# A change to a kernel

A Trainium2 kernel in raw Bass. Each change is traced through the code before it is run; then its result is given, and at the end why.

## The inputs

From the reference program:

~~~python
D_MODEL = 1024
BATCH = 1
SEQ = 512
DEPTH = 1
N_META = 16
BLOCK = 128
META_PAD = BLOCK - N_META
HEAD_DIM = 64
SB_HEADS = (D_MODEL // 2) // HEAD_DIM
RWKV_HEADS = (D_MODEL // 2) // HEAD_DIM
SB_WIDTH = SB_HEADS * HEAD_DIM
RWKV_WIDTH = RWKV_HEADS * HEAD_DIM
MIX_WIDTH = SB_WIDTH + RWKV_WIDTH
D_FF = 2816
W_LORA = 32
A_LORA = 32
G_LORA = 96
N_RWKV_COLS = 3 * RWKV_WIDTH + W_LORA + A_LORA + G_LORA
IN_COLS = 3 * SB_WIDTH + N_RWKV_COLS
RMS_EPS = 1e-6
LNX_EPS = 64e-5
GRID_W = 64
A_HEADS = 4
B_HEADS = 8
NA_ROWS_MAX = 8
NA_COLS = 16
C_HEADS = 8
C_KV_HEADS = 2
WINDOW = 128
T5_BUCKETS = 32
T5_MAX_DIST = 128
N_BRANCH = 3
BRANCH_W = 512
A_COLS = 3 * A_HEADS * 2 * HEAD_DIM
B_COLS = 3 * B_HEADS * HEAD_DIM
C_COLS = (C_HEADS + 2 * C_KV_HEADS) * HEAD_DIM
IN_COLS_2 = A_COLS + B_COLS + C_COLS
EPS = 1e-6
NEG = -1e30
_drawn_inputs = setup_inputs
def setup_inputs(seed=0):
    out = dict(first_inputs(seed))
    for name, value in second_inputs(seed + 1).items():
        if name != "x":
            out[name + "_2"] = value
    return out
def setup_inputs(seed=0):
    import zlib
    import numpy as np
    out = dict(_drawn_inputs(seed))
    spreads = {}
    factors = {'ffn1_norm': 4.651,
     'mix_norm': 2.909,
     'rwkv_w_up': 3.522,
     'rwkv_k_k': 20.167,
     'rwkv_k_a': 2.77,
     'rwkv_lnx_w': 21.291,
     'rwkv_lnx_b': 21.362,
     'ffn2_norm': 6.824,
     'lambda_q2_2': 4.614,
     'lambda_k2_2': 175.288,
     'subln_gain_2': 2.885,
     'sink_logits_2': 66.333,
     'norm_ffn2_2': 3.049}
    for name, (base, spread) in spreads.items():
        noise = np.random.default_rng([zlib.crc32(name.encode()), seed]).standard_normal(out[name].shape)
        drawn = base * np.exp(spread * noise) if base else spread * noise
        out[name] = __import__('jax').numpy.asarray(drawn.astype(out[name].dtype))
    for name, factor in factors.items():
        out[name] = (out[name] * factor).astype(out[name].dtype)
    return out
~~~

## The kernel

This version passes the check below. Parts that the changes do not touch are left out, as marked.

~~~python
import itertools
import math
from contextlib import ExitStack
import numpy as np
import concourse.bass as bass
from concourse import mybir
F32 = mybir.dt.float32
F32R = mybir.dt.float32r
ALU = mybir.AluOpType
ACT = mybir.ActivationFunctionType
AX = mybir.AxisListType
D = 1024
DT = D // 128
NM, SEQ = 16, 512
L = NM + SEQ
HALF = L // 2
DFF = 2816
FT = DFF // 128
HD = 64
# ... lines 20 to 27 left out
TOK = [(0, NM)] + [(NM + 128 * i, 128) for i in range(SEQ // 128)]
FULL, REAL = "all tokens", "real tokens"
NR, NSPLIT = 4, 3
SLOT = 1024
NREL = L + SEQ - 1
FRONT = CH - NM
LP = FRONT + L
VECS = {}
def _vec_columns():
    at = 0
# ... lines 38 to 95 left out
def weight_plan(dram):
# ... lines 97 to 119 left out
    some("w_out_2", DT)
    swiglu("ffn2_gate_2", "ffn2_up_2", "ffn2_down_2")
    return plan
def unit_places(dram):
    return {name: i for i, (name, _) in enumerate(weight_plan(dram))}
SEMAPHORES = (
    ["load", "cst", "eps", "small", "gate_up", "rows", "stored"]
    + [f"x{k}" for k in range(DT)] + [f"w_in{i}" for i in range(NR)]
    + ["w_hi", "w_lo", "w_used",
# ... lines 129 to 139 left out
GOES_ON = {"m1": ("lora", 8), "m2": ("knorm", 5), "gated": ("rkb", 4), "a_z": ("sb_z", 24),
# ... lines 141 to 143 left out
           "yh": ("kroot", 1), "over": ("kn", 1), "srec": ("lw", 0), "nt1": ("ran", 4), "nt2": ("am", 4),
           "fin": ("kp", 4), "a_sum": ("sb_scan", 8), "vr_sum": ("sb_diff", 8),
           "a_y": ("rk", 4), "a_den": ("chi", 4), "a_inv": ("rho", 4), "a_scl": ("bonus", 4),
           "a_nl": ("guard", 1), "vr_inv": ("rec", 1), "yl": ("ends", 4),
           "g_scaled": ("nb", 9), "g_prod": ("xc", 9), "g_sum": ("t1", 9), "m_lo": ("rs", 9),
# ... lines 149 to 153 left out
        self.engine, self.sems, self.passed = engine, sems, {}
    def wait_ge(self, name, value):
        if value > self.passed.get(name, 0):
            self.passed[name] = value
            self.engine.wait_ge(self.sems[name], value + GOES_ON.get(name, ("", 0))[1])
def taken_in_turn(takes, slots):
    at = {}
    for i, (name, _) in enumerate(takes):
        at[name] = (i % slots, takes[i - slots][1] if i >= slots else ("load", 0))
    return at
ROOTS = [2, 4, 5, 8, 7, 10, 11, 12]
FFN = [(FULL, "ffn1_gate", "ffn1_up", "ffn1_down", 0, 0), (REAL, "ffn2_gate", "ffn2_up", "ffn2_down", 2, 2),
       (FULL, "ffn1_gate_2", "ffn1_up_2", "ffn1_down_2", 3, 4),
       (REAL, "ffn2_gate_2", "ffn2_up_2", "ffn2_down_2", 6, 6)]
ROWS_OF_GRID = "all tokens, halves of whole rows"
# ... lines 169 to 177 stand in the diff
def mixer_order(units, engine):
    return [(units[r - late], step) for r in range(len(units) + 5) for late, step in STEPS[engine]
            if 0 <= r - late < len(units)]
def mixer_counts(units):
    count, made = {}, {}
    def event(name, *keys):
        made[name] = made.get(name, 0) + 1
        for key in keys:
            count[name, key] = made[name]
    for u, step in mixer_order(units, "PE"):
        kind, h, i = u
        heads = kind in ("a", "b", "c")
        if step == "scores" and kind == "a":
            event("a_z", (u, 0))
        if step == "scores" and heads:
# ... lines 193 to 197 left out
    for u, step in mixer_order(units, "ACT"):
        kind, h, i = u
# ... lines 200 to 210 left out
        if step == "yh" and kind in ("b", "c") and i == 3:
            event("yh", (4 if kind == "b" else 8) + h)
    for u, step in mixer_order(units, "DVE"):
        kind, h, i = u
        if step == "out" and kind == "a":
            event("a_y", u)
# ... lines 217 to 233 left out
        if step == "yl" and kind in ("b", "c") and i == 3:
            event("yl", (4 if kind == "b" else 8) + h)
    return count
def build(nc, dram, out):
    ctx = ExitStack()
    with ctx:
        S = {name: ctx.enter_context(nc.semaphore("s_" + name)) for name in SEMAPHORES}
        S.update({name: S[old] for name, (old, _) in GOES_ON.items()})
# ... lines 242 to 244 left out
        def place(name, at, *shape, dtype=F32):
            n = -(-int(np.prod(shape)) // 8) * 8
            assert at % 8 == 0 and at + n <= total_cols, (name, at, n, total_cols)
            while name in names:
                name += "_"
            names.add(name)
            t = nc.alloc_sbuf_tensor_at(name, [128, *shape], dtype, offset=base + 4 * at)
            return t[tuple(slice(None) for _ in range(len(shape) + 1))], at + n
        X, at = place("X", 0, DT, L)
        WR, at = place("WR", at, NR, SLOT)
        WH, at = place("WH", at, NSPLIT, SLOT, dtype=F32R)
        WL, at = place("WL", at, NSPLIT, SLOT, dtype=F32R)
        CST, at = place("CST", at, NCONST)
        VEC, at = place("VEC", at, NVEC)
        RT, at = place("RT", at, L)
        TMP, at = place("TMP", at, 4, L)
        SM, at = place("SM", at, 64)
        ENDS, at = place("ENDS", at, 4, 1 + SEQ // CH)
# ... lines 263 to 265 left out
        NHI, at = place("NHI", at, DT, L, dtype=F32R)
        NLO, at = place("NLO", at, DT, L, dtype=F32R)
        FREE = at
        ACC_2, _ = place("ACC_2", total_cols // 8 * 8 - 2 * L, L)
        ACC, _ = place("ACC", (total_cols - L) // 8 * 8, L)
        HH, at = place("HH", FREE, FT, L, dtype=F32R)
        HL, at = place("HL", at, FT, L, dtype=F32R)
        META, at = place("META", at, 2, DT, NM)
        FOLD, at = place("FOLD", at, 24)
        assert at <= total_cols // 8 * 8 - 2 * L
        PS = ctx.enter_context(nc.psum_tensor("PS", [128, 8, 512], F32))
        bias_rows = nc.dram_tensor("bias_rows", [2, 12, NREL], F32).ap()
        Y, KEEP = place("Y", FREE, DT, L)
        QK, at = place("QK", KEEP, 8, L)
        V, at = place("V", at, 5, 512)
        AT_RKV = at
        GAP = AT_RKV - KEEP
        CHANNELS, at = place("CHANNELS", KEEP, GAP + 12 * LP)
        RKV = CHANNELS[:, GAP:].rearrange("p (a n) -> p a n", a=12)
        WA, at = place("WA", at, L)
        XG, AFTER_XG = place("XG", at, L)
        RAW, _ = place("RAW", AFTER_XG, 2, L + 1)
        LORA, _ = place("LORA", AFTER_XG + 4 * L, 2, 512)
        KEEPS, at = place("KEEPS", AT_N, 4, 1344)
        PROD, at = place("PROD", at, 1344)
        RENEW, at = place("RENEW", at, 1344)
        assert at <= FREE
        AFTER, _ = place("AFTER", AFTER_XG, 1792)
        TURNED = [TMP.rearrange("p a n -> p (a n)")[:, 0:1792], AFTER]
        KAPPA, BETA = (CHANNELS[:, 4 * LP * i:4 * LP * (i + 1)].rearrange("p (a n) -> p a n", a=4) for i in range(2))
        LORA_G, at = place("LORA_G", KEEP + 8 * LP, 512)
        ST, at = place("ST", at, 2, 4, HD)
        assert at <= AT_RKV
        BOTH = CHANNELS[:, 0:2 * GAP].rearrange("p (w n) -> p w n", w=2)
        KROOT, _ = place("KROOT", AFTER_XG + 4 * L + 1024, HALF)
        BONUS, AFTER_BONUS = place("BONUS", AFTER_XG, 4, L)
        DEC, at = place("DEC", AT_N, 4, L)
        T, at = place("T", at, 12, L)
        assert at <= FREE
# ... lines 305 to 324 left out
        at = chunk_home(0, AT_N, None)
        at = chunk_home(1, at, None)
        at = chunk_home(2, at, 0)
        assert at <= FREE
        at = chunk_home(3, AFTER_BONUS, 768)
        assert at <= (total_cols - L) // 8 * 8
        RS, SA = (flat_tmp[:, 1536 + 256 * i:1792 + 256 * i].rearrange("p (a n) -> p a n", a=4) for i in range(2))
        STT, _ = place("STT", KEEP + 8 * LP + 1024, 4, HD)
        CEN, at = place("CEN", AFTER_BONUS, 4, L)
        HROOT, _ = place("HROOT", at, 128)
        YHI, _ = place("YHI", KEEP, DT, L, dtype=F32R)
        YLO, _ = place("YLO", AT_RKV, DT, L, dtype=F32R)
        QK2, at = place("QK2", FREE, 22, L)
        VA, at = place("VA", at, 5, 512)
        VB, at = place("VB", at, 5, 512)
        VC, AFTER_V = place("VC", at, 5, 128)
        ROWS, at = place("ROWS", AFTER_V, 2, NREL)
        HOT, at = place("HOT", at, NREL)
        TAB, at = place("TAB", at, 12)
        WIN, at = place("WIN", at, NREL)
        YL, at = place("YL", AFTER_V, 8, SEQ, dtype=F32R)
        VT, _ = place("VT", AFTER_V + 8 * SEQ - 64, 4, L)
        OA, at = place("OA", at, 16, 128)
        VMB, at = place("VMB", at, 6, 128)
        STAT, at = place("STAT", at, 6, 5, 2)
        NSINK, at = place("NSINK", at, NH)
        NORMS, at = place("NORMS", at, 4, 16)
        SQUARED, at = place("SQUARED", at, 128)
        assert at <= total_cols
        flat = TMP.rearrange("p a n -> p (a n)")
        VBO = flat[:, 0:1536].rearrange("p (a n) -> p a n", a=3)
        YH, at = place("YH", FREE, 12, SEQ, dtype=F32R)
        MH, at = place("MH", at, DT, SEQ, dtype=F32R)
        ML, at = place("ML", at, DT, SEQ, dtype=F32R)
        YL_C, at = place("YL_C", at, 4, SEQ, dtype=F32R)
        assert at <= AFTER_V
        P, at = place("P", AT_N, 6, L)
        PT, at = place("PT", at, 2, 896)
        HANK, at = place("HANK", at, 2, 912)
        BIAS, at = place("BIAS", at, 3, 544)
        assert at <= FREE
        SINK = SM[:, 8:16]
        def cst(name, rows=128, cols=128):
            return CST[0:rows, CONSTS[name]:CONSTS[name] + cols]
        def vec(name, i=0, lo=0, hi=128):
            return VEC[lo:hi, VECS[name] + i:VECS[name] + i + 1]
        def pcols(pair, R, lo=0, hi=128):
            return PS[lo:hi, 2 * pair:2 * pair + 2, 0:HALF] if R is FULL else PS[lo:hi, 2 * pair, 0:SEQ]
        def tcols(t, R):
            return t.rearrange("p (a b) -> p a b", a=2) if R is FULL else t[:, NM:L]
        def v2(t):
            return t.rearrange("p (a b) -> p a b", a=2)
        def two(pair):
            return PS[:, 2 * pair:2 * pair + 2, 0:HALF]
        def spans(pair, R):
# ... lines 380 to 383 left out
            return [(PS[:, 2 * pair, 0:SEQ], NM, L)]
# ... lines 385 to 430 left out
        takes += [(("w_out_2", m), ("w_added", DT + m + 1)) for m in range(DT)]
# ... lines 432 to 442 left out
        for m in range(DT):
            takes += [(("g", m, 0), ("g_sum", 2 * m + 1)), (("g", m, 1), ("g_sum", 2 * m + 2)),
                      (("g", m, 2), ("m_lo", m + 1))]
# ... lines 446 to 451 left out
        units = mixer_units()
        count = mixer_counts(units)
        heads_of = [u for u in units if u[0] in ("a", "b", "c")]
        place_of = {u: k for k, u in enumerate(heads_of)}
        def ahead(u, n):
            k = place_of[u] - n
# ... lines 458 to 462 left out
        def pe_product(e, q, pair_name, parts, halves, R, done, ready=None):
            pair, free = pair_of[pair_name]
            q.wait_ge(*free)
            kt, total = 0, sum(n for _, n in parts)
# ... lines 467 to 494 left out
        def pe_spread(e, q, s, R):
            pair, _ = pair_of["root", s]
# ... lines 497 to 502 left out
        def act_root(e, q, s, R):
            pair, _ = pair_of["root", s]
# ... lines 505 to 509 left out
        def act_spread(e, q, s, R):
            pair, _ = pair_of["root", s]
            q.wait_ge("spread", s + 1)
            e.activation(RT[:, NM:L], PS[:, 2 * pair, 0:SEQ], ACT.Copy).then_inc(S["rt"], 1)
            if R is FULL:
                e.activation(RT[:, 0:NM], PS[:, 2 * pair + 1, 0:NM], ACT.Copy).then_inc(S["rt"], 1)
# ... lines 516 to 519 left out
        def act_split(e, q, i):
            if i < len(plan):
                w = plan[i][1].shape[1]
                q.wait_ge(f"w_in{i % NR}", 16 * (i // NR + 1))
                q.wait_ge("w_used", i - NSPLIT + 1)
                e.activation(WH[:, i % NSPLIT, 0:w], WR[:, i % NR, 0:w], ACT.Copy).then_inc(S["w_hi"], 1)
        def dve_split(e, q, i):
            if i < len(plan):
                w = plan[i][1].shape[1]
                q.wait_ge("w_hi", i + 1)
                e.tensor_tensor(WL[:, i % NSPLIT, 0:w], WR[:, i % NR, 0:w],
                                WH[:, i % NSPLIT, 0:w].bitcast(F32), ALU.subtract).then_inc(S["w_lo"], 1)
# ... lines 532 to 539 left out
        def pool_squares(e, q, s, R):
            for k in range(1, DT):
                slot, _ = tmp_of["sq", s, k]
# ... lines 543 to 546 left out
        def act_gained(e, q, gain, k, R):
            hi, x = tcols(NHI[:, k, :], R), tcols(X[:, k, :], R)
            e.activation(hi, x, ACT.Copy, scale=vec(gain, k)).then_inc(S["n_hi"], 1)
        def dve_gained(e, q, ng, gain, k, R):
            hi, lo, x = (tcols(t[:, k, :], R) for t in (NHI, NLO, X))
            q.wait_ge("n_hi", DT * ng + k + 1)
            e.scalar_tensor_tensor(out=lo, in0=x, scalar=vec(gain, k), in1=hi.bitcast(F32), op0=ALU.mult,
                                   op1=ALU.subtract).then_inc(S["n_lo"], 1)
# ... lines 555 to 558 left out
        def act_to_meta(e, q, m):
            e.activation(NHI[:, m, NM:L], X[:, m, NM:L], ACT.Copy, scale=GAINS[:, m:m + 1]).then_inc(S["n_hi"], 1)
# ... lines 561 to 566 left out
            if m == 0:
                q.wait_ge("meta_gain", 1)
                e.activation(NHI[:, :, 0:NM], META[:, 0], ACT.Copy).then_inc(S["meta_hi"], 1)
                e.activation(META[:, 1], X[:, :, 0:NM], ACT.Square).then_inc(S["meta_sq"], 1)
        def dve_to_meta(e, q, m):
# ... lines 572 to 576 left out
            e.scalar_tensor_tensor(out=NLO[:, m, NM:L], in0=X[:, m, NM:L], scalar=GAINS[:, m:m + 1],
                                   in1=NHI[:, m, NM:L].bitcast(F32), op0=ALU.mult, op1=ALU.subtract).then_inc(S["n_lo"], 1)
            if m == 1:
                q.wait_ge("meta_hi", 1)
                e.tensor_tensor(NLO[:, :, 0:NM], META[:, 0], NHI[:, :, 0:NM].bitcast(F32),
                                ALU.subtract).then_inc(S["meta_lo"], 1)
# ... lines 583 to 585 left out
        def pool_to_meta(e, q):
            for k in range(1, DT):
                for s, dst in ((3, ACC), (4, ACC_2)):
                    done = 21 + 2 * k - 4 + s
                    slot, _ = tmp_of["sq", s, k]
# ... lines 591 to 593 left out
        def pe_two_roots(e, q):
            _, free = pair_of["root", 4]
# ... lines 596 to 627 left out
        def act_folded_spread(e, q):
            q.wait_ge("spread", 4)
            e.activation(RT[:, NM:L], PS[:, 2 * TWO_PAIR, 0:SEQ], ACT.Copy).then_inc(S["rt"], 1)
            e.activation(RT[:, 0:NM], PS[:, 2 * TWO_PAIR + 1, 0:NM], ACT.Copy).then_inc(S["rt"], 1)
# ... lines 632 to 639 left out
        def act_old_spread(e, q):
            q.wait_ge("spread", 5)
            e.activation(ACC_2[:, NM:L], PS[:, 2 * pair_of["root", 3][0], 0:SEQ], ACT.Copy).then_inc(S["rt"], 1)
        def pe_ffn(e, q, f):
            R, gate, up, down, ng, s = FFN[f]
            for m in range(FT):
                if m == 0 and f == 2:
                    q.wait_ge("meta_lo", 1)
                pe_product(e, q, ("gate", f, m), [((gate, m), DT)], norm_halves, R, "w_used",
# ... lines 649 to 655 left out
                pe_product(e, q, ("up", f, m), [((up, m), DT)], norm_halves, R, "w_used")
# ... lines 657 to 660 left out
            for m in range(DT):
                pe_product(e, q, ("down", f, m), [((down, m, a), (min(a + SLOT, DFF) - a) // 128) for a in DOWN],
                           lambda k: (HH[:, k, :], HL[:, k, :]), R, "w_used",
                           (lambda k: ("h_lo", FT * f + k + 1)) if m == 0 else None)
        def act_ffn(e, q, f, after):
            R, gate, up, down, ng, s = FFN[f]
            for m in range(FT):
                slot, _ = tmp_of["h", f, m]
                tt = tcols(TMP[:, slot, :], R)
# ... lines 670 to 682 left out
                e.activation(tt, tt, ACT.Silu).then_inc(S["silu"], 1)
                q.wait_ge("h2", FT * f + m + 1)
                e.activation(tcols(HH[:, m, :], R), tt, ACT.Copy).then_inc(S["h_hi"], 1)
# ... lines 686 to 690 left out
        def dve_ffn(e, q, f, after):
            R, gate, up, down, ng, s = FFN[f]
            for m in range(FT):
                slot, free = tmp_of["h", f, m]
                tt = tcols(TMP[:, slot, :], R)
# ... lines 696 to 702 left out
                q.wait_ge("w_used", U[gate, m] + 1)
                q.wait_ge("rt", ROOTS[s])
                q.wait_ge(*free)
                e.tensor_tensor(tt, pcols(pair_of["gate", f, m][0], R), tcols(RT, R),
                                ALU.mult).then_inc(S["scaled"], 1)
                q.wait_ge("silu", done)
                q.wait_ge("w_used", U[up, m] + 1)
                e.tensor_tensor(tt, tt, pcols(pair_of["up", f, m][0], R), ALU.mult).then_inc(S["h1"], 1)
                q.wait_ge("h1", done)
                e.tensor_tensor(tt, tt, tcols(RT, R), ALU.mult).then_inc(S["h2"], 1)
                q.wait_ge("h_hi", done)
                e.tensor_tensor(tcols(HL[:, m, :], R), tt, tcols(HH[:, m, :], R).bitcast(F32),
                                ALU.subtract).then_inc(S["h_lo"], 1)
# ... lines 716 to 719 left out
            for m in range(DT):
                for a in DOWN:
                    dve_split(e, q, U[down, m, a] + 2)
                q.wait_ge("w_used", U[down, m, DOWN[-1]] + 1)
# ... lines 724 to 737 left out
        def pe_values(e, q, name, cols):
            per = SLOT // cols
            taken = [pair_of[name, x] for x in range(3)]
            for _, free in taken:
                q.wait_ge(*free)
            for u in range(DT // per):
# ... lines 744 to 754 left out
                last.then_inc(S["w_used"], 1)
        def act_values(e, q, name, cols, dst, s, done):
            units = DT // (SLOT // cols)
            for u in range(units):
                act_split(e, q, U[name, u] + 2)
            q.wait_ge("w_used", U[name, units - 1] + 1)
            q.wait_ge("rt", ROOTS[s])
            for t, (a, n) in enumerate(TOK):
                pair, _ = pair_of[name, t // 2]
                e.activation(dst[0:n, t, :], PS[0:n, 2 * pair + t % 2, 0:cols], ACT.Copy,
                             scale=RCOL[0:n, t:t + 1]).then_inc(S[done], 1)
        def dve_head(e, q, name, sem, i, dst, by, s):
            q.wait_ge("w_used", U[name] + 1)
# ... lines 768 to 770 left out
        def dve_grid_head(e, q, name, i, at, by):
            pair, _ = pair_of["head", "qk2", i]
            q.wait_ge("w_used", U[name] + 1)
# ... lines 774 to 780 left out
        def pe_project_1(e, q):
            for i, name in enumerate(heads_1):
                pe_product(e, q, ("head", "qk", i), [(name, DT)], norm_halves, FULL, "w_used",
# ... lines 784 to 789 left out
            for i, name in enumerate(shift_1):
                pe_product(e, q, ("shift", i), [(name, DT)], norm_halves, FULL, "w_used")
# ... lines 792 to 801 left out
        def dve_project_1(e, q):
# ... lines 803 to 812 left out
            for i, name in enumerate(shift_1):
# ... lines 814 to 821 left out
                q.wait_ge("w_used", U[name] + 1)
# ... lines 823 to 828 left out
                e.tensor_tensor(TMP[0:rows, slot, :], RAW[0:rows, r, 0:L], RAW[0:rows, r, 1:L + 1],
                                ALU.subtract).then_inc(S["sh_diff"], 1)
# ... lines 831 to 841 left out
        for kind, p in ("z", 0), ("z", 1), ("t", 0), ("z", 2), ("v", 0), ("t", 1), ("z", 3), ("v", 1), ("t", 2), ("v", 2), ("t", 3), ("v", 3):
            parts = {"z": [(x, 0) for x in range(3)], "t": [(x, y) for x in range(2) for y in range(4)], "v": [(0, 0)]}
            sb_order += [(kind, p, x, y) for x, y in parts[kind]]
        def pe_breaking(e, q):
# ... lines 846 to 848 left out
            for kind, p, x, y in sb_order:
# ... lines 850 to 872 left out
                if kind == "v":
                    q.wait_ge("sb_pt", 8 * p + 8)
                    q.wait_ge("sb_copy", p)
                    pieces = [(NM, 0, 0, 0, SEQ)]
                    for j in range(4):
                        pieces += [(127, j + 1, sb_place[j], 128 * j, 128)]
                        if j < 3:
                            pieces += [(128, j + 1, sb_place[j] + 128, 128 * j + 128, SEQ - 128 * j - 128)]
# ... lines 881 to 887 left out
        def act_breaking(e, q):
# ... lines 889 to 891 left out
            for kind, p, x, y in sb_order:
# ... lines 893 to 900 left out
                if kind == "t":
# ... lines 902 to 906 left out
                    e.activation(TURNED[x][0:rows, at:at + w], PS[0:rows, 4 + n % 3, 0:w],
                                 ACT.Copy).then_inc(S["sb_pt"], 1)
        def dve_breaking(e, q):
            q.wait_ge("sb_ends", 5)
            def copied(p):
                q.wait_ge("sb_val", p + 1)
                e.tensor_copy(Y[:, p, NM:L], PS[:, 7, 0:SEQ]).then_inc(S["sb_copy"], 1)
            for h in range(NH):
# ... lines 915 to 922 left out
                e.tensor_tensor(KEEPS[:, h % 4, 0:1343], PROD[:, 1:1344], PROD[:, 0:1343],
                                ALU.subtract).then_inc(S["sb_diff"], 1)
            copied(2)
            copied(3)
        def pool_breaking(e, q):
            q.wait_ge("w_used", U["in_wag", 1] + 1)
# ... lines 929 to 1199 left out
        def act_rwkv(e, q):
            for c, k in mixed_order:
                NB, XC, TU, BCV, LT, PM, VH = chunk_homes[c % 4]
                if k == 1:
                    for g in range(2):
# ... lines 1205 to 1208 left out
                        e.activation(at, PS[:, chunk_bank["tr", c, g][0], 0:512 - 256 * g],
                                     ACT.Copy).then_inc(S["bcv"], 1)
                if k == 2:
                    q.wait_ge("xv", c + 1)
                    q.wait_ge("rs", c - 3)
                    e.activation(VH, four(chunk_bank["xv", c][0]), ACT.Copy).then_inc(S["vh"], 1)
                if 3 <= k < 13 and k % 2 == 1:
                    x = (k - 3) // 2
                    q.wait_ge("half", pm_at[c, x])
                    e.activation(PM, four(chunk_bank["half", c, x][0]), ACT.Copy).then_inc(S["pm"], 1)
                if k == 14:
                    q.wait_ge("solved", c + 1)
                    q.wait_ge("outs", c - 1)
                    e.activation(SA, four(chunk_bank["solve", c][0]), ACT.Copy, scale=-1.0).then_inc(S["sa"], 1)
                if k == 15 and c > 0:
                    t0 = NM + CH * (c - 1)
                    q.wait_ge("outs", c)
                    e.activation(Y[:, 4:8, t0:t0 + CH], four(chunk_bank["outs", c][0]), ACT.Copy).then_inc(S["yb"], 1)
# ... lines 1227 to 1263 left out
                    e.tensor_tensor(STT, four(chunk_bank["update", c][0]), ST[:, c % 2], ALU.add).then_inc(S["grown"], 1)
# ... lines 1265 to 1327 left out
        def act_head_norm(e, q):
# ... lines 1329 to 1333 left out
            for c in range(4):
                e.activation(CEN[:, c, NM:L], PS[:, CEN_BANK[c], :], ACT.Copy, scale=vec("lnx_w", c)).then_inc(S["mean"], 1)
            q.wait_ge("m2", 1)
            e.activation(HROOT, PS[:, SUM_BANK, 0:128], ACT.Sqrt, bias=EPSV[:, 1:2], scale=1.0 / HD).then_inc(S["sdev"], 1)
            for c in range(4):
                q.wait_ge("fin", c + 1)
                e.activation(YHI[:, 4 + c, NM:L], Y[:, 4 + c, NM:L], ACT.Copy).then_inc(S["y_hi"], 1)
        def dve_head_norm(e, q):
# ... lines 1342 to 1344 left out
            for k in range(4):
                e.tensor_copy(YHI[:, k, NM:L], Y[:, k, NM:L]).then_inc(S["y_hi"], 1)
                q.wait_ge("y_hi", k + 1)
                e.tensor_tensor(YLO[:, k, NM:L], Y[:, k, NM:L], YHI[:, k, NM:L].bitcast(F32),
                                ALU.subtract).then_inc(S["y_lo"], 1)
# ... lines 1350 to 1362 left out
            def rest(c):
                q.wait_ge("y_hi", 4 + c + 1)
                e.tensor_tensor(YLO[:, 4 + c, NM:L], Y[:, 4 + c, NM:L], YHI[:, 4 + c, NM:L].bitcast(F32),
                                ALU.subtract).then_inc(S["y_lo"], 1)
# ... lines 1367 to 1374 left out
        def pe_out(e, q, name, halves, ready):
            parted = PARTED if name == "w_out" else 0
            for k in range(4, DT):
                for m in range(parted):
                    last = pe_out_part(e, q, m, k, False)
                    if k == DT - 1:
                        last.then_inc(S["w_used"], 1)
            for m in range(parted, DT):
                pe_product(e, q, (name, m), [((name, m), DT)], halves, REAL, "w_used", ready if m == 0 else None)
# ... lines 1384 to 1390 left out
        def dve_out(e, q, name, gain, ng, first):
            for m in range(DT):
                if name != "w_out" or m > 0:
                    dve_split(e, q, U[name, m] + 2)
                q.wait_ge("w_used", U[name, m] + 1)
                e.tensor_tensor(X[:, m, NM:L], PS[:, out_bank(name, m), 0:SEQ], X[:, m, NM:L],
# ... lines 1397 to 1403 left out
        def pe_project_2(e, q):
            for i, name in enumerate(heads_2):
                pe_product(e, q, ("head", "qk2", i), [(name, DT)], norm_halves,
                           ROWS_OF_GRID if name[0] in ("b_q", "b_k", "b_v") else FULL, "w_used",
# ... lines 1408 to 1435 left out
        def act_project_2(e, q):
            for i, name in enumerate(heads_2):
# ... lines 1438 to 1445 left out
                if i == 20:
                    for t, cols in enumerate(grid_tiles):
# ... lines 1448 to 1452 left out
                        e.activation(dst, PS[0:n, 2 * pair_of["b_t", t // 2][0] + t % 2, :], ACT.Copy).then_inc(S["v_out2"], 1)
# ... lines 1454 to 1456 left out
        def dve_project_2(e, q):
# ... lines 1458 to 1483 left out
            e.scalar_tensor_tensor(out=SM[:, 4:5], in0=SM[:, 3:4], scalar=-lam_init, in1=SM[:, 2:3], op0=ALU.add,
                                   op1=ALU.subtract).then_inc(S["lam"], 1)
            e.tensor_scalar(SM[:, 5:6], vec("subln"), 1.0 - lam_init, None, ALU.mult).then_inc(S["lam"], 1)
        def pool_project_2(e, q):
# ... lines 1488 to 1507 left out
            q.wait_ge("w_used", U["c_v", 0] + 1)
# ... lines 1509 to 1512 left out
            used = s // 2 + 1
            return s % 2, ("hank%d" % (s % 2), 16 * used if s < 4 else 32 + 64 * (used - 2))
        def blocks_of(u):
            kind, h, i = u
            return 4 if kind == "a" else 2 if kind == "b" else min(i + 1, 3) - max(i - 1, 0) + 1
        def p_slot(u):
            return 2 * place_of[u] % 6
        def probs(u, x):
            kind, h, i = u
            if kind == "a":
                return P[:, p_slot(u) + x, :]
            total = NM + 128 * blocks_of(u)
            return P[:, p_slot(u):p_slot(u) + 2, :].rearrange("p a n -> p (a n)")[:, x * total:(x + 1) * total]
        def parts_of(u, x):
            w = 128 * blocks_of(u)
# ... lines 1528 to 1543 stand in the diff
            return NORMS[:, 0, place_of[u]:place_of[u] + 1]
        def window_of(u):
            kind, h, i = u
            if kind == "b":
                return slice(NM + 8 * SEEN[i], NM + 8 * SEEN[i] + 256)
            return slice(NM + 128 * max(i - 1, 0), NM + 128 * (min(i + 1, 3) + 1))
        def halves_of_heads(p):
            return [slice(HD * x, HD * x + HD) for x in range(2)]
        def value_tile(u, x, y):
            kind, h, i = u
            if kind == "c":
                g = h // 2
                return VC[:, 1 + max(i - 1, 0) + y, HD * g:HD * g + HD]
            cols = slice(128 * h + HD * x, 128 * h + HD * x + HD)
            if i in (0, 3):
                return VB[:, 1 + (2 if i == 3 else 0) + y, cols]
            return VBO[:, i - 1 + y, cols]
        def pe_mixers(e, q):
# ... lines 1562 to 1564 left out
            for u, step in mixer_order(units, "PE"):
                kind, h, i = u
                heads = kind in ("a", "b", "c")
                if step == "turn" and heads:
                    slot, n = p_slot(u), blocks_of(u)
                    q.wait_ge("a_scl", count["a_scl", u])
                    q.wait_ge("a_pt", 2 * place_of[u])
# ... lines 1572 to 1586 left out
                if step == "values" and heads:
                    slot, n, o = place_of[u] % 2, blocks_of(u), out_of(u)
                    q.wait_ge("a_pt", count["a_pt", u])
# ... lines 1590 to 1605 left out
                if step == "scores" and heads:
                    banks = score_banks(u)
                    if kind == "a":
                        for half in range(2):
                            cols = slice(half * HALF, (half + 1) * HALF)
                            if ahead(u, 1):
                                done = "a_sum" if half else "a_min"
                                q.wait_ge(done, count[done, (ahead(u, 1), 1)])
# ... lines 1614 to 1619 left out
                    else:
                        before = ahead(u, 1 if ahead(u, 2)[0] == "a" and ahead(u, 1)[0] == "a" else 2)
                        q.wait_ge("a_sum", count["a_sum", (before, 1)])
# ... lines 1623 to 1628 left out
        def act_mixers(e, q):
            for u, step in mixer_order(units, "ACT"):
                kind, h, i = u
                heads = kind in ("a", "b", "c")
                if step == "pt" and heads:
                    slot, n = place_of[u] % 2, blocks_of(u)
                    q.wait_ge("a_turn", count["a_turn", u])
                    if ahead(u, 2):
                        q.wait_ge("a_val", count["a_val", ahead(u, 2)])
                    if kind == "c":
                        wide = PT[:, slot, 0:768].rearrange("p (x n) -> p x n", x=2)[:, :, 0:128 * n]
                        e.activation(wide, PS[:, 4:6, 0:128 * n], ACT.Copy).then_inc(S["a_pt"], 1)
                    else:
                        e.activation(PT[:, slot, 0:512], PS[:, 4, :], ACT.Copy).then_inc(S["a_pt"], 1)
                    meta = NM if kind == "a" else 2 * NM
                    q.wait_ge("pad", 2)
                    e.activation(PT[0:meta, slot, 768:896], PS[0:meta, 5, 384:512], ACT.Copy).then_inc(S["a_pt"], 1)
                if step == "exp" and heads:
                    for x in range(2):
                        p = probs(u, x)
                        q.wait_ge("a_sum", count["a_sum", (u, x)])
                        into = l_first(u) if kind == "a" and x == 0 else stat(u, 2, x)
                        e.activation(p, p, ACT.Exp, bias=stat(u, 0, x), scale=-1.0, accum_out=into).then_inc(S["a_exp"], 1)
                    if kind == "c":
                        q.wait_ge("a_sink", count["a_sink", u])
                        e.activation(stat(u, 3, 0, 2), stat(u, 3, 0, 2), ACT.Exp).then_inc(S["a_sexp"], 1)
                if step == "square" and kind == "a":
                    k = place_of[u]
                    q.wait_ge("a_y", count["a_y", u])
                    if ahead(u, 1):
                        q.wait_ge("a_sq", count["a_sq", ahead(u, 1)])
                    e.activation(SQUARED, OA[:, k, :], ACT.Square, accum_out=NORMS[:, 1, k:k + 1]).then_inc(S["a_sq"], 1)
                if step == "yh" and kind in ("b", "c") and i == 3:
# ... lines 1662 to 1670 stand in the diff
            q.wait_ge("a_z", count["a_z", (u, 0 if kind == "a" else 1)])
            if ahead(u, 3):
                q.wait_ge("a_turn", count["a_turn", ahead(u, 3)])
            if kind == "a":
                strip, loaded = strip_of(u)
                q.wait_ge(*loaded)
                for half in range(2):
                    cols = slice(half * HALF, (half + 1) * HALF)
                    bias = backwards(strip, 527 + 128 * i - half * HALF, [(1, HALF)])
                    q.wait_ge("a_z", count["a_z", (u, half)])
                    for x in range(2):
                        if half:
                            q.wait_ge("a_min", count["a_min", (u, x)])
                        e.tensor_tensor_reduce(P[:, slot + x, cols], PS[:, 2 * half + x, 0:HALF], bias, -1.0,
                                               stat(u, 1, x) if half else -3 * NEG, ALU.add, ALU.min,
# ... lines 1686 to 1693 left out
            if kind == "c":
# ... lines 1695 to 1705 left out
                for x in range(2):
                    q.wait_ge("a_min", count["a_min", (u, x)])
# ... lines 1708 to 1711 left out
                q.wait_ge("a_sum", count["a_sum", (u, 1)])
                e.tensor_tensor(stat(u, 3, 0, 2), stat(u, 0, 0, 2), SINK[:, 2 * h:2 * h + 2],
                                ALU.add).then_inc(S["a_sink"], 1)
        def dve_mixers(e, q):
# ... lines 1716 to 1718 left out
            for u, step in mixer_order(units, "DVE"):
                kind, h, i = u
                heads = kind in ("a", "b", "c")
                if step == "out" and kind == "a":
                    q.wait_ge("a_val", count["a_val", u])
                    e.tensor_copy(OA[:, place_of[u], :], out_of(u)).then_inc(S["a_y"], 1)
                if step == "soft" and heads:
                    dve_soft(e, q, u)
                if step == "join" and kind == "a":
                    slot = p_slot(u)
                    q.wait_ge("a_exp", count["a_exp", (u, 1)])
                    e.reciprocal(stat(u, 4, 1), stat(u, 2, 1)).then_inc(S["a_inv"], 1)
                    q.wait_ge("lam", 4)
                    q.wait_ge("a_inv", count["a_inv", u])
                    e.scalar_tensor_tensor(out=stat(u, 3, 1), in0=stat(u, 4, 1), scalar=SM[:, 4:5], in1=l_first(u),
                                           op0=ALU.mult, op1=ALU.mult).then_inc(S["a_nl"], 1)
                    q.wait_ge("a_nl", count["a_nl", u])
                    e.scalar_tensor_tensor(out=P[:, slot, :], in0=P[:, slot + 1, :], scalar=stat(u, 3, 1),
                                           in1=P[:, slot, :], op0=ALU.mult, op1=ALU.add).then_inc(S["a_scl"], 1)
                if step == "join" and kind in ("b", "c"):
                    q.wait_ge("a_exp", count["a_exp", (u, 1)])
                    if kind == "c":
                        q.wait_ge("a_sexp", count["a_sexp", u])
                        e.tensor_tensor(stat(u, 2, 0, 2), stat(u, 2, 0, 2), stat(u, 3, 0, 2),
                                        ALU.add).then_inc(S["a_den"], 1)
                        q.wait_ge("a_den", count["a_den", u])
                    e.reciprocal(stat(u, 4, 0, 2), stat(u, 2, 0, 2)).then_inc(S["a_inv"], 1)
                    q.wait_ge("a_inv", count["a_inv", u])
                    for x in range(2):
                        e.tensor_scalar(probs(u, x), probs(u, x), stat(u, 4, x), None, ALU.mult).then_inc(S["a_scl"], 1)
                if step == "yl" and kind in ("b", "c") and i == 3:
                    k = (4 if kind == "b" else 8) + h
# ... lines 1751 to 1761 stand in the diff
            if s >= 2:
                before = ("a", s - 2, 3) if s < 6 else ("c", s - 6, 3)
                q.wait_ge("a_sum", count["a_sum", (before, 1)])
            pieces = [(0, h, 0, [[1, 912]], 0, 912)] if kind == "a" else []
            for x in range(0 if kind == "a" else 2):
                pieces += [(1, 4 + 2 * h + x, 256, [[1, 384]], 448 * x, 384),
                           (0, 4 + 2 * h + x, 512, [[128, 4], [1, NM]], 448 * x + 384, 4 * NM)]
            for row, head, first, dims, at, n in pieces:
                src = bass.AP(tensor=bias_rows.tensor, offset=(row * 12 + head) * NREL + first, ap=[[1, 128]] + dims)
                dst = HANK[:, s % 2, at:at + n]
                if len(dims) == 2:
                    dst = dst.rearrange("p (a b) -> p a b", b=dims[1][1])
                e.dma_start(dst, src).then_inc(S["hank%d" % (s % 2)], 16)
        def sync_bias(e, q, b):
            if b >= 3:
                q.wait_ge("a_sum", count["a_sum", (("b", (b - 3) // 4, (b - 3) % 4), 1)])
            slot = BIAS[:, b % 3, 0:1]
            windows = bass.AP(tensor=slot.tensor, offset=slot.offset, ap=[list(slot.ap[0]), [288, 2], [1, 256]])
            e.dma_start(windows, dram["rpb_windows"][b // 4, b % 4]).then_inc(S["rpb%d" % (b % 3)], 16)
        def sync_mixers(e, q):
            q.wait_ge("w_used", U["c_v", 0] + 1)
            q.wait_ge("rows", 16)
            for h in range(2):
                sync_strip(e, q, "a", h)
            for b in range(3):
                sync_bias(e, q, b)
            for kind, h in (("a", 2), ("a", 3), ("c", 0), ("c", 1)):
# ... lines 1789 to 1796 stand in the diff
            for m in range(DT):
                for j, b in enumerate(BRANCHES):
                    t = 3 * m + j
                    if t == 2:
                        q.wait_ge("yl", 8)
                        for h in range(4):
                            q.wait_ge("f_scl", h + 1)
                            for y in range(4):
                                last = e.transpose(late_bank(h)[:, 128 * y:128 * y + 128], OA[:, 4 * h + y, :], cst("ident"))
                            last.then_inc(S["a_turn"], 1)
                    pe_product(e, q, ("g_gate", t), [(("w_gate_2", b * DT + m), DT)], norm_halves, REAL, "w_used",
# ... lines 1808 to 1814 stand in the diff
                act_gained(e, q, "norm_mix_2", k, REAL)
            q.wait_ge("vr_sum", 2)
            e.activation(NORMS[:, 2, :], NORMS[:, 2, :], ACT.Sqrt, scale=1.0 / 128).then_inc(S["vr_root"], 1)
            for m in range(DT):
                for j, b in enumerate(BRANCHES):
                    t, (slot, _) = 3 * m + j, tmp_of["g", m, j]
                    tt = TMP[:, slot, 0:SEQ]
                    act_split(e, q, U["w_gate_2", b * DT + m] + 2)
                    if t == 2:
                        for h in range(4):
                            q.wait_ge("a_turn", 48 + h + 1)
                            e.activation(YH[:, h, :], late_bank(h), ACT.Copy, scale=SM[:, 5:6]).then_inc(S["yh"], 1)
                    act_split(e, q, U["w_branch_2", b * DT + m] + 2)
                    q.wait_ge("g_scaled", t + 1)
                    e.activation(tt, tt, ACT.Sigmoid).then_inc(S["g_sig"], 1)
                q.wait_ge("g_sum", 2 * m + 2)
                e.activation(MH[:, m, :], tt, ACT.Copy).then_inc(S["m_hi"], 1)
        def dve_gates(e, q):
# ... lines 1833 to 1839 left out
            for m in range(DT):
                for j, b in enumerate(BRANCHES):
                    t, (slot, free) = 3 * m + j, tmp_of["g", m, j]
                    tt = TMP[:, slot, 0:SEQ]
                    gate, branch = U["w_gate_2", b * DT + m], U["w_branch_2", b * DT + m]
                    dve_split(e, q, gate + 2)
                    if t == 2:
                        for h in range(4):
                            q.wait_ge("yh", 8 + h + 1)
                            e.scalar_tensor_tensor(out=YL[:, h, :], in0=late_bank(h), scalar=SM[:, 5:6],
                                                   in1=YH[:, h, :].bitcast(F32), op0=ALU.mult,
                                                   op1=ALU.subtract).then_inc(S["yl"], 1)
# ... lines 1852 to 1855 left out
                        q.wait_ge("vr_inv", 1)
                        for h in range(4):
                            oa, by = OA[:, 4 * h:4 * h + 4, :], NORMS[:, 3, 4 * h:4 * h + 4]
                            by = bass.AP(tensor=by.tensor, offset=by.offset, ap=[list(by.ap[0]), [1, 4], [0, 128]])
                            e.tensor_tensor(oa, oa, by, ALU.mult).then_inc(S["f_scl"], 1)
                    q.wait_ge("w_used", gate + 1)
                    q.wait_ge(*free)
                    e.tensor_tensor(tt, PS[:, 2 * pair_of["g_gate", t][0], 0:SEQ], RT[:, NM:L],
                                    ALU.mult).then_inc(S["g_scaled"], 1)
                    q.wait_ge("g_sig", t + 1)
                    q.wait_ge("w_used", branch + 1)
                    e.tensor_tensor(tt, tt, PS[:, 2 * pair_of["g_branch", t][0], 0:SEQ],
                                    ALU.mult).then_inc(S["g_prod"], 1)
                    if j > 0:
                        q.wait_ge("g_prod", t + 1)
                        q.wait_ge("g_sum", 2 * m + j - 1)
                        e.tensor_tensor(tt, tt, TMP[:, tmp_of["g", m, j - 1][0], 0:SEQ], ALU.add).then_inc(S["g_sum"], 1)
                q.wait_ge("m_hi", m + 1)
                e.tensor_tensor(ML[:, m, :], tt, MH[:, m, :].bitcast(F32), ALU.subtract).then_inc(S["m_lo"], 1)
        def sync_weights(e, q, first, end):
            for i in range(first, min(end, len(plan))):
                q.wait_ge("w_lo", i - NR + 1)
                view = plan[i][1]
                e.dma_start(WR[:, i % NR, 0:view.shape[1]], view).then_inc(S["w_in%d" % (i % NR)], 16)
        def sync_program(e):
            q = Waits(e, S)
            for k in range(DT):
                e.dma_start(X[:, k, NM:L], dram["x_real"][:, k, :]).then_inc(S["x%d" % k], 16)
                if k < 2:
                    sync_weights(e, q, k, k + 1)
            e.dma_start(CST[:, :], dram["consts"]).then_inc(S["cst"], 16)
            before_mixers = U["c_v", 0] + NSPLIT + NR
            sync_weights(e, q, 2, before_mixers)
            sync_mixers(e, q)
            sync_weights(e, q, before_mixers, len(plan))
            for k in range(DT):
                q.wait_ge("normed", DT + k + 1)
# ... lines 1893 to 1913 left out
        def scalar_program(e):
# ... lines 1915 to 1943 left out
            act_out(e, q, "w_out_2", "norm_ffn2_2", 6, DT)
            act_ffn(e, q, 3, lambda m: act_square(e, q, 7, m, REAL))
            act_root(e, q, 7, REAL)
            act_spread(e, q, 7, REAL)
        def tensor_program(e):
            q = Waits(e, S)
            q.wait_ge("load", 32)
            q.wait_ge("cst", 16)
            pe_ffn(e, q, 0)
            pe_project_1(e, q)
            pe_breaking(e, q)
            pe_prepare(e, q)
            pe_rwkv(e, q)
            pe_head_norm(e, q)
            pe_out(e, q, "w_out", lambda k: (YHI[:, k, :], YLO[:, k, :]), lambda k: ("y_lo", k + 1))
            pe_ffn(e, q, 1)
            pe_ffn(e, q, 2)
            pe_project_2(e, q)
            pe_mixers(e, q)
            pe_gates(e, q)
            pe_out(e, q, "w_out_2", lambda k: (MH[:, k, :], ML[:, k, :]), lambda k: ("m_lo", k + 1))
            pe_ffn(e, q, 3)
            pe_final(e, q, 7)
        def vector_program(e):
            q = Waits(e, S)
            q.wait_ge("load", 32)
            e.memset(EPSV[:, 0:1], EPS).then_inc(S["eps"], 1)
            e.memset(EPSV[:, 1:2], LNX_EPS).then_inc(S["eps"], 1)
            for k in range(DT):
                q.wait_ge("x%d" % k, 16)
                if 0 < k < 3:
                    dve_split(e, q, k - 1)
                dve_gained(e, q, 0, "ffn1_norm", k, FULL)
            q.wait_ge("cst", 16)
            dve_ffn(e, q, 0, lambda m: dve_gained(e, q, 1, "mix_norm", m, FULL))
            dve_project_1(e, q)
            dve_breaking(e, q)
            dve_prepare(e, q)
            dve_rwkv(e, q)
# ... lines 1983 to 1992 left out
            dve_out(e, q, "w_out_2", "norm_ffn2_2", 6, DT)
# ... lines 1994 to 2011 left out
def layout(i):
# ... lines 2013 to 2035 left out
    for name, key in [("ffn1_gate", "ffn1_w_gate"), ("ffn1_up", "ffn1_w_up"), ("ffn1_down", "ffn1_w_down"),
                      ("ffn2_gate", "ffn2_w_gate"), ("ffn2_up", "ffn2_w_up"), ("ffn2_down", "ffn2_w_down"),
                      ("w_out", "w_out"), ("ffn1_down_2", "w_ffn1_out_2"), ("ffn2_down_2", "w_ffn2_out_2"),
                      ("w_out_2", "w_out_2")]:
# ... lines 2040 to 2050 left out
    for n, at in (("a", 0), ("b", 1536)):
# ... lines 2052 to 2063 left out
    for p, g, q, x in itertools.product(range(4), range(4), range(128), range(2)):
        c, r = 16 * g + q // 8, q % 8
        first = min(max(c - 8, 0), 48)
        at = 8 * (first - SEEN[g])
# ... lines 2068 to 2070 left out
def kernel(**inputs):
# ... lines 2072 to 2076 left out
    out = nc.dram_tensor("out", [128, DT, SEQ], F32, kind="ExternalOutput").ap()
# ... lines 2078 to 2080 left out
    return y.transpose(2, 1, 0).reshape(1, SEQ, D)
~~~

## The check

Each version is built for the chip and then run in the instruction-level simulator with its race detector on. The run must end, and the outputs must be finite and agree with the reference within bounds. A version can fail by a data race, a semaphore race, a deadlock, NaN or inf, wrong values, a read of memory that it has not written, or a refusal by the build. The simulator fills memory that was never written with NaN and refuses most reads of bytes that still belong to an earlier tile.

## Change 1, to the kernel above

~~~diff
--- before.py
+++ after.py
@@ -169,9 +169,9 @@
 DOWN = list(range(0, DFF, SLOT))
 def mixer_units():
     units = [("a", h, i) for h in range(4) for i in range(4)]
-    for p in range(4):
-        units += [("b", p, g) for g in range(4)]
-    return units + [("c", p, i) for p in range(4) for i in range(4)]
+    for p, i in itertools.product(range(4), range(4)):
+        units += [("b", p, i), ("c", p, i)]
+    return units
 STEPS = {"PE": [(3, "turn"), (4, "values"), (0, "scores")],
          "ACT": [(3, "pt"), (1, "exp"), (5, "square"), (5, "yh")],
          "DVE": [(5, "out"), (1, "soft"), (2, "join"), (5, "yl")]}
@@ -1528,16 +1528,18 @@
             return (slice(0, w), slice(w, w + NM)) if x == 0 else (slice(NM, NM + w), slice(0, NM))
         def score_banks(u):
             return [0, 1] if u[0] == "a" else [2 * (place_of[u] % 2) + x for x in range(2)]
+        def out_bank_of(kind):
+            return PS[:, 6 if kind == "b" else 7, :]
         def out_of(u):
             kind, h, i = u
-            return PS[:, 6 + place_of[u] % 2, 0:128] if kind == "a" else PS[:, 6 + h % 2, 128 * i:128 * i + 128]
+            return PS[:, 6 + place_of[u] % 2, 0:128] if kind == "a" else out_bank_of(kind)[:, 128 * i:128 * i + 128]
         def out_free(u):
             kind, h, i = u
             if kind == "a":
                 return ("a_y", count["a_y", ahead(u, 2)] if ahead(u, 2) else 0)
-            if kind == "b" and h < 2:
-                return ("a_y", 15 + h)
-            return ("yl", count["yl", (4 if kind == "b" else 8) + h - 2])
+            if h == 0:
+                return ("a_y", 15 if kind == "b" else 16)
+            return ("yl", count["yl", (4 if kind == "b" else 8) + h - 1])
         def stat(u, field, x, n=1):
             return STAT[:, place_of[u] % 6, field, x:x + n]
         def l_first(u):
@@ -1662,9 +1664,9 @@
                     q.wait_ge("a_val", count["a_val", u])
                     if kind == "b":
                         e.activation(YH[:, 4 + h, :].rearrange("p (r c) -> p c r", r=8),
-                                     PS[:, 6 + h % 2, :].rearrange("p (c r) -> p c r", r=8), ACT.Copy).then_inc(S["yh"], 1)
+                                     out_bank_of(kind).rearrange("p (c r) -> p c r", r=8), ACT.Copy).then_inc(S["yh"], 1)
                     else:
-                        e.activation(YH[:, 8 + h, :], PS[:, 6 + h % 2, :], ACT.Copy).then_inc(S["yh"], 1)
+                        e.activation(YH[:, 8 + h, :], out_bank_of(kind), ACT.Copy).then_inc(S["yh"], 1)
         def dve_soft(e, q, u):
             kind, h, i = u
             banks, slot = score_banks(u), p_slot(u)
@@ -1751,11 +1753,11 @@
                     q.wait_ge("yh", count["yh", k])
                     if kind == "b":
                         e.tensor_tensor(YL[:, k, :].rearrange("p (r c) -> p c r", r=8),
-                                        PS[:, 6 + h % 2, :].rearrange("p (c r) -> p c r", r=8),
+                                        out_bank_of(kind).rearrange("p (c r) -> p c r", r=8),
                                         YH[:, k, :].bitcast(F32).rearrange("p (r c) -> p c r", r=8),
                                         ALU.subtract).then_inc(S["yl"], 1)
                     else:
-                        e.tensor_tensor(YL_C[:, h, :], PS[:, 6 + h % 2, :], YH[:, k, :].bitcast(F32),
+                        e.tensor_tensor(YL_C[:, h, :], out_bank_of(kind), YH[:, k, :].bitcast(F32),
                                         ALU.subtract).then_inc(S["yl"], 1)
         def sync_strip(e, q, kind, h):
             s = h if kind == "a" else 4 + h
@@ -1789,8 +1791,8 @@
                 sync_strip(e, q, kind, h)
             for b in range(3, 16):
                 sync_bias(e, q, b)
-            for h in range(2, 4):
-                sync_strip(e, q, "c", h)
+                if b in (6, 10):
+                    sync_strip(e, q, "c", 2 if b == 6 else 3)
         def late_bank(h):
             return PS[:, 2 * h + 1, :]
         def pe_gates(e, q):
@@ -1808,7 +1810,7 @@
                                (lambda k: ("n_lo", 5 * DT + k + 1)) if t == 0 else None)
                     pe_product(e, q, ("g_branch", t), [(("w_branch_2", b * DT + m), 4)],
                                lambda k, b=b: (YH[:, 4 * b + k, :], YL_C[:, k, :] if b == 2 else YL[:, 4 * b + k, :]), REAL,
-                               "w_used", (lambda k, j=j: ("yl", 4 * j + k + 1)) if m == 0 else None)
+                               "w_used", (lambda k, b=b: ("yl", count["yl", 4 * b + k] if b else 9 + k)) if m == 0 else None)
         def act_gates(e, q):
             q.wait_ge("a_val", 48)
             for k in range(DT):
~~~

### Trace

1. The hunks in order.
 - `mixer_units`: the 16 "a" units keep places 0 to 15. Then b(p,i) takes place 16+2(4p+i) and c(p,i) the next one. This moves every count, `p_slot`, `score_banks` and STAT slot of the b and c units.
 - `out_bank_of`, `out_of`: all b outputs go to PSUM bank 6 and all c outputs to bank 7 (before, 6 + h % 2).
 - `out_free`: waits on `a_y` 15 or 16 for h = 0, else on `yl` of the previous pair of the same kind.
 - The ACT `yh` and DVE `yl` steps read the new bank; they write YH, YL and YL_C.
 - `sync_mixers`: strips c2 and c3 follow biases 6 and 10 (semaphores hank0, hank1, rpb0 to rpb2).
 - `pe_gates`: the `yl` waits use `count` for branches 1 and 2, and 9+k for branch 0.

2. Score banks. Does c(0,0) overwrite scores still in use? Place 16 takes banks 0,1 and waits on `ahead(u, 1)`, place 15. Place 17 takes banks 2,3; `ahead(u, 1)` is b, so `before` is place 15, the last "a" unit. Place 18 waits on place 16, which held banks 0,1. The last, 47, waits on 45. The P slots stay 2·place % 6, and the widest c unit needs 2·(16+384) = 800 of 1056 columns. This closes.

3. Output banks. Bank 6 was last held by place 14 (`a_y` 15) and bank 7 by place 15 (`a_y` 16), so h = 0 is covered. For h = 1, b(1,0) is place 24 and its "values" come in PE round 28. It needs `yl` of b(0), which DVE issues in round 22+5 = 27. That needs ACT's `yh` in round 27, which needs `a_val` of place 22, PE round 26. For c(1,0), PE round 29 needs DVE round 28. Every wait points to an earlier round or to an earlier step of the chain, so no cycle forms. The subtraction reads the bank after `yh`, and its `yl` increment releases it. This closes.

4. Strips and biases. Can sync block in front of something needed? After b = 6 (waits on b(0,3), place 22), strip c2 has s = 6 and waits on `a_sum` of ("c",0,3), place 23. By then biases 0 to 6 are queued, which covers b(1,2), place 28, and c(0,3) uses strip c0. Bias 7 waits on place 24 and serves place 30. After b = 10 (waits on place 30), strip c3 waits on c(1,3), place 31. It is needed at c(3,0), place 41. The counts for c strips stay 32+64·(used−2), as each makes four DMAs of 16. There is no deadlock, and a strip slot is overwritten only after its last reader.

5. Gate waits. The `yl` events now come b0, c0, b1, c1, so the counts are 2k+1 for b and 2k+2 for c. The "a" heads add 9 to 12. The wait `yl` 8 at t == 2 still means all eight mixer events. For branch 0, 9+k names the right increment. This closes.

6. Destinations now written while later b units still run. All offsets are in 4-byte columns from FREE. YH holds 12·512 = 6144 columns over QK2 (22·528 = 11616). Heads 4 to 7 lie in 2048 to 4096, QK2 slots 3 to 7. Heads 8 to 11 lie in 4096 to 6144, slots 7 to 11. Which head owns each slot stands in omitted lines, so this place is left open; if slots 8 to 11 are b's queries by pair, each dies before its own c pair ends.

7. YL_C. `YL_C, at = place("YL_C", at, 4, SEQ, dtype=F32R)` follows YH, MH and ML: 6144 + 4096 + 4096 = 14336. Head h therefore covers 14336+512h to 14848+512h. On the other side QK2 ends at 11616, VA at 14176, VB at 16736 and VC at 17376. YL_C thus lies over VB. Before the change every b unit preceded the first c unit. Does a b unit now read VB after or during a YL_C write?

8. Take h = 1, i = 0. `return VB[:, 1 + (2 if i == 3 else 0) + y, cols]` with y = 0, x = 0 reads tile 1, columns 128 to 192: 14176+512+128 = 14816 to 14880. YL_C head 0 covers 14336 to 14848, so columns 14816 to 14848 are shared, on all partitions that the value tile uses.

9. The timing of those two accesses:
 - DVE writes YL_C[0] in the "yl" step of c(0,3), place 23, round 28, after `q.wait_ge("yh", count["yh", k])`. ACT's `yh` waits on `a_val` of place 23, PE round 27.
 - PE reads the VB tile in "values" of b(1,0), place 24, round 28. Printed waits there are `a_pt` of place 24, filled in ACT round 27, and `out_free`, which is `yl` count 1 (b0), filled in DVE round 27. The write's own increment is `yl` count 2, which this read does not wait for.

10. Does anything else hold the DVE write until the PE read ends? In DVE round 28 the soft of place 27 needs scores of PE round 27, and the join of place 26 needs exp of place 26. ACT round 28 runs pt of place 25, which waits on `a_turn` of place 25; PE issues "turn" before "values" in round 28, so that increment comes before the read. Its other wait, `a_val` of `ahead(u, 2)`, is place 23. None needs `a_val` of place 24. The write and the read are therefore unordered both ways. Engines are independent processors ordered only by semaphores, as the Trainium skill states in its architecture page.

11. The lines between 1590 and 1605 of "values" are left out. An omitted `yl` wait there could at best put the write first, and then the read gets residuals in place of values. The same pattern recurs: YL_C[1] covers 14848 to 15360. b(2,0) reads tile 1 columns 256 to 384, at 14944 to 15072, in PE round 36, while DVE writes in round 36 (place 31+5). b(3,0) reads 15072 to 15200 in round 44, well after that write, so its values are wrong on every normal schedule.

12. Weighing. The bank split, the strip order and the gate counts hold. The fault is the lifetime of VB: c's low halves land in YL_C, over VB, while b pairs 1 to 3 still read it. The first meeting is YL_C[0] against the value read of b(1,0), with no semaphore either way, which the race detector should report. Wrong values for b pair 3 come later in the run, so a data race is the forecast, with wrong values as the fallback.

Verdict before the run: it fails with a data race (chance of passing: 4 in 100).

### Result

The version failed with a data race.

~~~text
RaceCondition: Single-core race (core 0)
WRITE(YL_C_131) without proper synchronization with prior op READ(VB_114) which is PE instruction #13632, but this WRITE is only synchronized with PE instructions through #13630.
Prior Instruction I-18826 :  PE Matmult out=[dt.float32@PS_set+3072:[[4096, 64], [1, 128]]] in=[dt.float32@PT_133_set:[[1792, 128], [1, 128]], dt.float32@VB_114_set+640:[[2560, 128], [1, 64]]] start_tensor_calc=False stop_tensor_calc=False tile_size=(128, 64) tile_position=(0, 0) 
Current Instruction I-24635 : DVE TensorTensor wait:S[s_kroot]>=3 out=[dt.float32r@YL_C_131_set:[[2048, 128], [1, 512]]] in=[dt.float32@PS_set+3584:[[4096, 128], [1, 512]], dt.float32@YH_128_set+4096:[[6144, 128], [1, 512]]] op=AluOpType.subtract  update:S[s_ends]++1
~~~

## Trying a fix

Steps 7 to 9 found this fault: PE #13632 reads VB_114 at byte +640, column 160 (tile 1, x = 1) of `b(1,0)`, under `YL_C_131`; the DVE subtraction waits only `s_kroot` 3 (`yh` 2). Swapping VA and VB puts YL_C over VA, dead after the "a" units.

~~~diff
--- before.py
+++ after.py
@@ -336,6 +336,6 @@
         YLO, _ = place("YLO", AT_RKV, DT, L, dtype=F32R)
         QK2, at = place("QK2", FREE, 22, L)
+        VB, at = place("VB", at, 5, 512)
         VA, at = place("VA", at, 5, 512)
-        VB, at = place("VB", at, 5, 512)
         VC, AFTER_V = place("VC", at, 5, 128)
         ROWS, at = place("ROWS", AFTER_V, 2, NREL)
~~~

VB now covers 11616 to 14176, under MH and ML, which are written only after `a_val` 48; VA covers 14176 to 16736 and holds all of YL_C, 14336 to 16384. Both are 2560 columns, so AFTER_V stays. DVE has waited for every "a" unit's `a_val` before its first YL_C write. The remaining risk is the QK2 slots 8 to 11 under YH heads 8 to 11, whose owners are left out; if they are b queries by pair, this passes. Chance of passing: 80 in 100.

The patched version passed the check.

The patched version passes, which bears out the swap and the guess that QK2 slots 8 to 11 are free in time; that VA is dead by then was read from its name, as its reader is left out. Nothing was run on a chip. `VB_114_set+640` counts elements: "byte +640, column 160" and "x = 1" should be column 640 and x = 0. "under MH and ML": only ML covers VB. The fault is cured; no wait or overlap is given up.

## Why change 1 failed

The rule broken: a write must be ordered after every earlier read of its bytes, and where the reader runs on another engine, semaphore waits must give that order. It comes from the message and the layout. In the kernel before the change all b units preceded c(0,3) in PE order, so its `a_val` covered every VB read.

A chip would be harmed too: the Trainium skill's architecture page orders engines only by semaphores, and b(3,0) reads 15072 to 15200 after YL_C head 1 was written there (not run).

The trace in hindsight. Steps 7 to 9 decided it and hold on the overlap and the missing wait. Two statements are false. Step 9: "Printed waits there are `a_pt` of place 24, filled in ACT round 27, and `out_free`". Only `a_pt` is printed in the "values" step; `out_free` is printed as a function, its call is not. Step 3 leans on the same unseen call. Step 1: "This moves every count, `p_slot`, `score_banks` and STAT slot of the b and c units" claims too much: b(0,0) keeps place 16, c(3,3) keeps place 47, and each b unit that stood at an even place keeps banks 0 and 1; nothing later rests on it. Step 6 guessed at the slot owners; the patched version leaves YH over QK2 and passes, which settles that doubt for the simulator, as it does the bank, strip and gate-count steps. Step 11's later overlaps at b(2,0) and b(3,0) are gone in the patched version, since YL_C no longer touches VB.

To carry over. When a change interleaves phases that ran one after another, list every buffer placed over an earlier phase's operand by address, and check that each write to it is still ordered after every earlier read of the bytes that the write covers.
